# Modulated two-layer block: delta-rule recurrence, spatial gating MLP and routed experts

A Trainium2 kernel in raw Bass, and a series of changes to it. Each change is traced through the code, then its result is given.

The kernel is written as one instruction stream per engine, and explicit counting semaphores order the streams against each other. All SBUF buffers are column ranges of a single `arena`; weight units pass through a ring of `RING = 6` slots that the sync engine fills, each load adding 16 to `loaded[n % RING]`. The recurrence runs eight `STEPS`, two directions over four chunks each, in which the PE writes the eight PSUM banks while the scalar and vector engines evacuate them. A spatial gating MLP, and in each of two layers sixteen routed experts taken in pairs, mostly by a hardware loop, follow on the same banks. The GpSimd engine builds the constants and masks, counting each of those instructions on `cst` as it finishes.

## The inputs

The reference program's inputs, by name, type and shape:

~~~text
x: float32 [1, 256, 1024]
c: float32 [1, 1024]
ctx: float32 [1, 256, 1024]
c_ctx: float32 [1024]
w_mod: float32 [2, 1024, 6144]
b_mod: float32 [2, 6144]
norm1_g: float32 [2, 1024]
norm2_g: float32 [2, 1024]
rw_mu: float32 [1, 6, 1024]
rw_wr: float32 [1, 1024, 1024]
rw_wk: float32 [1, 1024, 1024]
rw_wv: float32 [1, 1024, 1024]
rw_wo: float32 [1, 1024, 1024]
rw_w0: float32 [1, 2, 1024]
rw_w1: float32 [1, 2, 1024, 64]
rw_w2: float32 [1, 2, 64, 1024]
rw_a0: float32 [1, 2, 1024]
rw_a1: float32 [1, 2, 1024, 64]
rw_a2: float32 [1, 2, 64, 1024]
rw_v0: float32 [0, 1024]
rw_v1: float32 [0, 1024, 32]
rw_v2: float32 [0, 32, 1024]
rw_g1: float32 [1, 1024, 128]
rw_g2: float32 [1, 128, 1024]
rw_kk: float32 [1, 1024]
rw_ka: float32 [1, 1024]
rw_rk: float32 [1, 16, 64]
rw_lnx_g: float32 [1, 1024]
rw_lnx_b: float32 [1, 1024]
sg_w_in: float32 [1, 1024, 4096]
sg_b_in: float32 [1, 4096]
sg_ln_g: float32 [1, 2048]
sg_ln_b: float32 [1, 2048]
sg_w_s: float32 [1, 16, 128, 128]
sg_b_s: float32 [1, 16, 128]
sg_w_out: float32 [1, 2048, 1024]
w_router: float32 [1024, 16]
router_bias: float32 [16]
ex_w_gate: float32 [2, 16, 1024, 512]
ex_w_up: float32 [2, 16, 1024, 512]
ex_w_down: float32 [2, 16, 512, 1024]
final_g: float32 [1024]
~~~

## The kernel

This version passes the check below. Parts that the changes do not touch are left out, as marked.

~~~python
import concourse.bass as bass
from concourse import mybir
from contextlib import ExitStack
from math import exp
F32 = mybir.dt.float32
ACT = mybir.ActivationFunctionType
ALU = mybir.AluOpType
AX = mybir.AxisListType
P = 128
D = 1024
KT = D // P
T = 256
NT = T // P
HEADS, HS = 16, 64
GRID_W = 64
EXPERTS, FFN = 16, 512
FT = FFN // P
HALF = 2048
VG = HALF // P
UNIT = 4096
RING = 6
DECAY = exp(-0.5)
LEVELS = [2, 4, 8, 16, 32, 64]
def bc(ap, dim, shape):
    return ap.unsqueeze(dim).broadcast_to(shape)
def build(nc, A, out):
    ctx = ExitStack()
    with ctx:
        def sem(name):
            return ctx.enter_context(nc.semaphore(name))
        ARENA = 52864
        arena = ctx.enter_context(nc.sbuf_tensor("arena", [P, ARENA], F32))
        psum = ctx.enter_context(nc.psum_tensor("psum", [P, 8 * 512], F32))
        def bank(i):
            return psum[:, 512 * i:512 * i + 512]
        class Place:
            def __init__(self, at):
                self.at = at
            def __call__(self, *dims):
# ... lines 40 to 63 left out
        KEEP_END = keep.at
# ... lines 65 to 73 left out
        RING_AT = KEEP_END
# ... lines 75 to 83 left out
        V = rw(4, D)
# ... lines 85 to 94 left out
        TEMP_AT = rw.at
        wo = [arena[:, KEEP_END + UNIT * s:KEEP_END + UNIT * (s + 1)] for s in range(2)]
        lora1 = arena[:, TEMP_AT - NT * D:TEMP_AT + 1024].rearrange("p (w k c) -> p w k c", w=3, c=P)
        pj = Place(TEMP_AT + 1024)
        hT = pj(KT, 2 * T)
        xx = pj(KT, 2 * T)
        xj = [pj(KT, 2 * T), pj(KT, 2 * T)]
        slots2 = [pj(UNIT), pj(UNIT)]
        xtok = arena[:, pj.at - 4 * UNIT:pj.at - 3 * UNIT].rearrange("p (t d) -> p t d", d=D)
        xcT = xx[:, 0:4, :].rearrange("p a b -> p (a b)").rearrange("p (k t) -> p k t", t=T)
        sq0 = xx[:, 4:8, :].rearrange("p a b -> p (a b)").rearrange("p (k t) -> p k t", t=T)
        prow = arena[:, pj.at - UNIT:pj.at - UNIT + 3 * P].rearrange("p (a b) -> p a b", b=P)
        rs0 = arena[:, pj.at - 3 * UNIT:pj.at - 3 * UNIT + T]
        ck = Place(TEMP_AT)
        AT, BT, KTl, RT = ck(KT, P), ck(KT, P), ck(KT, P), ck(KT, P)
        Btok, Ktok = ck(D), ck(D)
        buf1, buf2 = ck(HEADS, P), ck(HEADS, P)
        X, XT, T1 = ck(HEADS, P), ck(HEADS, P), ck(HEADS, P)
        sig, icl, D0, D1, E2 = ck(KT, P), ck(KT, P), ck(KT, P), ck(KT, P), ck(KT, P)
        W, U, S = ck(D), ck(D), ck(KT, P)
        yo = Place(TEMP_AT)
        lng, lnb = yo(D), yo(D)
        ysq, gT, ygT = yo(NT, D), yo(KT, T), yo(KT, T)
        ym, yv, yr = yo(NT * HEADS), yo(NT * HEADS), yo(NT * HEADS)
        mx = Place(RING_AT + RING * UNIT)
        h2T = mx(KT, T)
        sq = mx(KT, T)
# ... lines 122 to 163 left out
        gm_in = sem("gmlp_rows_in")
        u_pj, u_gl, v_pj, v_add, v_gl, v_ln0, v_sd, v_ln, ws_tr, ws_ev, sp_mm, sp_ev, go_mm = map(sem, (
            "u_proj", "u_gelu", "v_proj", "v_biased", "v_gelu", "v_var", "v_sd", "v_normed", "ws_transposed", "ws_ready",
            "spatial_done", "spatial_gated", "gmlp_out"))
        f_T, f_ev, stored = sem("out_transposed"), sem("out_ready"), sem("out_stored")
        CONSTS = [0]
        U_MOD0, U_EX0, U_MOD1 = 0, 12, 60
        U_WIN, U_WS, U_WOUT, U_EX1 = 72, 80, 81, 85
        U_EX = [U_EX0, U_EX1]
        def landed(eng, n):
            eng.wait_ge(loaded[n % RING], 16 * (n // RING + 1))
        STEPS = [(d, c) for d in range(2) for c in ((0, 1, 2, 3) if d == 0 else (1, 0, 3, 2))]
        def lat_before(n):
            return n // 4 * 2 + max(0, n % 4 - 2)
        def entered_before(n):
            return n - (n + 3) // 4
        def handed_before(n):
            return n // 4 * 3 + n % 4
        block = ctx.enter_context(nc.Block())
        @block.sync
        def _(sp):
            def unit(n, src):
                sp.dma_start(ring[n % RING].rearrange("p (k f) -> p k f", f=src.shape[-1]), src)\
                  .then_inc(loaded[n % RING], 16)
# ... lines 188 to 276 left out
        def _(pool):
            at = 0
            for name, n in (("c", 8), ("c_ctx", 8), ("norm1_g", 16), ("norm2_g", 16), ("rw_w0", 16), ("rw_a0", 16),
                            ("rw_kk", 8), ("rw_ka", 8), ("rw_rk", 8), ("final_g", 8)):
                src = A[name]
                while len(src.shape) > 1:
                    src = src.rearrange("a b c -> (a b c)") if len(src.shape) == 3 else src.rearrange("a b -> (a b)")
                pool.dma_start(prow[at:at + n, 0, :], src.rearrange("(r p) -> r p", p=P)).then_inc(rows_in, 16)
                at += n
            pool.dma_start(prow[at:at + 16, 0, :], A["sg_b_in"][0, 0:HALF].rearrange("(r p) -> r p", p=P)).then_inc(rows_in, 16)
            pool.dma_start(prow[0:96, 1, :], A["b_mod"].rearrange("l (r p) -> (l r) p", p=P)).then_inc(rows_in, 16)
            pool.dma_start(prow[0:48, 2, :], A["rw_mu"][0].rearrange("j (r p) -> (j r) p", p=P)).then_inc(rows_in, 16)
            pool.dma_start(wr, A["w_router"].rearrange("(k p) e -> p k e", p=P)).then_inc(small_in, 16)
            pool.dma_start(rbias, A["router_bias"].partition_broadcast(P)).then_inc(small_in, 16)
            made = [0]
            def make(ins):
                made[0] += 1
                ins.then_inc(cst, 1)
                pool.wait_ge(cst, made[0])
            make(pool.memset(ident, 0.0))
            make(pool.memset(ones, 1.0))
            for i, v in enumerate((1e-6, 64e-5, 1e-5)):
                make(pool.memset(epsc[:, i:i + 1], v))
            make(pool.memset(tie, 0.0))
            make(pool.affine_select(out=ident, in_=ident, compare_op=ALU.not_equal, fill=1.0, base=0,
                                    pattern=[[-1, P]], channel_multiplier=1))
            for i in range(1, 4):
                make(pool.memset(tie[:, 4 * i:4 * i + i], 1.0))
            CONSTS[0] = made[0]
            pool.wait_ge(mod_done, 12)
            make(pool.memset(hones, 0.0))
            make(pool.memset(merge_mask, 0.0))
            make(pool.memset(strict, 1.0))
            make(pool.memset(incl, 1.0))
            make(pool.memset(rksel, 0.0))
            for h in range(2):
                make(pool.memset(hones[64 * h:64 * h + 64, 64 * h:64 * h + 64], 1.0))
            for d, (step, cm) in enumerate(((1, -1), (-1, 1))):
                make(pool.affine_select(out=strict[:, d, :], in_=strict[:, d, :], compare_op=ALU.is_gt, fill=0.0,
                                        base=0, pattern=[[step, P]], channel_multiplier=cm))
                make(pool.affine_select(out=incl[:, d, :], in_=incl[:, d, :], compare_op=ALU.is_ge, fill=0.0,
                                        base=0, pattern=[[step, P]], channel_multiplier=cm))
            views = []
            for d in range(2):
                for i, m in enumerate([1] + LEVELS):
                    v = merge_mask[:, 7 * d + i, :].rearrange("p (b c) -> p b c", c=2 * m)
                    v = v[:, :, 0:m] if d == 0 else v[:, :, m:2 * m]
                    make(pool.memset(v, 1.0))
                    views.append((d, m, v))
            for d, m, v in views:
                first = m if d == 0 else 0
                make(pool.affine_select(out=v, in_=v, compare_op=ALU.is_ge, fill=0.0, base=-first,
                                        pattern=[[-2 * m, P // (2 * m)], [0, m]], channel_multiplier=1))
            for d, m, v in views:
                first = m if d == 0 else 0
                make(pool.affine_select(out=v, in_=v, compare_op=ALU.is_ge, fill=0.0, base=first + m - 1,
                                        pattern=[[2 * m, P // (2 * m)], [0, m]], channel_multiplier=-1))
            CONSTS.append(made[0])
        @block.scalar
        def _(act):
            act.wait_ge(rows_T, 3)
            act.wait_ge(cst, CONSTS[0])
            for i in range(3):
                n = (P, 96, 48)[i]
# ... lines 341 to 348 left out
            def norm(q, src, sqb, rsb):
                act.activation(sqb, src, ACT.Square).then_inc(n_sq, 1)
                act.wait_ge(n_ss, q + 1)
                act.activation(rsb, bank(0)[:, 0:T], ACT.Sqrt, bias=epsc[:, 0:1], scale=1.0 / D).then_inc(n_rt, 1)
# ... lines 353 to 375 left out
            for n, (d, c) in enumerate(STEPS):
                lat, last = c >= 2, n % 4 == 3
                nl = lat_before(n)
                for m in range(8):
                    act.wait_ge(z_mm, 4 * n + m // 4 + 1)
                    if m == 0 and n > 0:
                        act.wait_ge(bk_tok, 4 * handed_before(n))
                        act.wait_ge(til_r, n)
                        if nl:
                            act.wait_ge(bon_mm, nl)
                    act.activation(sig[:, m, :], psum[:, P * m:P * m + P], ACT.Sigmoid, bias=w0_cols[d][:, m:m + 1]).then_inc(z_sig, 1)
                for m in range(8):
                    act.wait_ge(z_mm, 4 * n + 2 + m // 4 + 1)
                    act.activation(icl[:, m, :], psum[:, 1024 + P * m:1024 + P * m + P], ACT.Sigmoid, bias=a0_cols[d][:, m:m + 1]).then_inc(z_sig, 1)
                act.wait_ge(lmid_r, 2 * n + 2)
                act.activation(smid, lmid, ACT.Exp, scale=-DECAY).then_inc(e_r, 1)
# ... lines 392 to 401 left out
                act.wait_ge(w1_mm, 2 * n + 2)
                act.copy(W, psum[:, 0:1024]).then_inc(w1_ev, 1)
                for i in range(6):
                    for g in range(4):
# ... lines 406 to 408 left out
                act.wait_ge(u_mm, 2 * n + 2)
                act.copy(U, psum[:, 1024:2048]).then_inc(u_ev, 1)
            act.wait_ge(g_mm, 4)
            act.copy(gT, psum[:, 2048:4096].rearrange("p (k t) -> p k t", t=T)).then_inc(g_ev, 1)
            act.wait_ge(var_r, 1)
            act.activation(yr, yv, ACT.Sqrt).then_inc(sd_r, 1)
            def router(l):
                act.wait_ge(lg_mm, l + 1)
                act.activation(route[:, 0:32], bank(1)[:, 0:32], ACT.Sigmoid).then_inc(sc_r, 1)
                act.wait_ge(gt_T, l + 1)
                act.copy(route[0:16, 384:640], bank(2)[0:16, 0:T]).then_inc(gt_ev, 1)
                for b in range(8):
                    act.wait_ge(gb_mm, 8 * l + b + 1)
                    act.copy(gbc[:, 2 * b:2 * b + 2, :], bank(b).rearrange("p (a t) -> p a t", t=T)).then_inc(gb_ev, 1)
            def silu(l, q, hf):
                act.wait_ge(eg, q + 1)
                if not (isinstance(q, int) and q < 2):
                    act.wait_ge(sgg_r, q - 1)
                act.activation(sg[:, hf, :], bank(4 + 2 * hf), ACT.Silu).then_inc(sg_r, 1)
            def moe(l):
                for e in range(2):
                    for hf in range(2):
                        silu(l, 32 * l + 2 * e + hf, hf)
                with act.Fori(1, EXPERTS // 2) as i:
                    for e in range(2):
                        for hf in range(2):
                            silu(l, i * 4 + (32 * l + 2 * e + hf), hf)
            act.wait_ge(x_r, 1)
            norm(2, xT, sq, rs)
            router(0)
            moe(0)
            act.wait_ge(moe_x, 8)
            norm(3, xT, sq, rs)
            for m in range(16):
                act.wait_ge(u_pj, m // 2 * 2 + 2)
                act.activation(uT[:, m, :], bank(m // 2)[:, T * (m % 2):T * (m % 2) + T], ACT.Gelu,
                               bias=bu_cols[:, m:m + 1]).then_inc(u_gl, 1)
            for q in range(8):
                u, t = q // 2, q % 2
                act.wait_ge(v_add, q + 1)
                act.activation(vtok[:, t, 512 * u:512 * u + 512], vtok[:, t, 512 * u:512 * u + 512], ACT.Gelu).then_inc(v_gl, 1)
# ... lines 450 to 460 left out
            for t in range(2):
                act.wait_ge(f_T, 2 * t + 2)
                act.copy(tok_out[:, t, :], psum[:, 1024 + 1024 * t:2048 + 1024 * t]).then_inc(f_ev, 1)
        @block.vector
        def _(dve):
            steps = [0]
            def link(ins):
                steps[0] += 1
                ins.then_inc(dst, 1)
                dve.wait_ge(dst, steps[0])
            def send_step(ins):
                steps[0] += 1
                ins.then_inc(dst, 1)
            def mods(l):
# ... lines 475 to 484 left out
                dve.wait_ge(dst, steps[0])
            def norm(q, src, dest, scale, shift, rsb):
                dve.wait_ge(n_rt, q + 1)
                link(dve.reciprocal(rsb, rsb))
                link(dve.tensor_tensor(dest, src, bc(rsb, 1, [P, KT, T]), ALU.mult))
                for k in range(KT):
                    if shift is None:
                        ins = dve.tensor_scalar(dest[:, k, :], dest[:, k, :], scale[:, k:k + 1], None, ALU.mult)
                    else:
                        ins = dve.tensor_scalar(dest[:, k, :], dest[:, k, :], scale[:, k:k + 1], shift[:, k:k + 1], ALU.mult, ALU.add)
                    if k < KT - 1:
                        send_step(ins)
                dve.wait_ge(dst, steps[0])
                ins.then_inc(n_h, 1)
# ... lines 499 to 531 left out
            dve.wait_ge(pj_ev, 27)
            dve.wait_ge(cst, CONSTS[1])
            for k in range(KT):
                send_step(dve.tensor_scalar(kkT[:, k, :], kT[:, k, :], kk_cols[:, k:k + 1], None, ALU.mult))
# ... lines 536 to 538 left out
            for k in range(KT):
                dve.wait_ge(kk_ss, k + 1)
                dve.tensor_scalar(xj[1][:, k, :], bank(k), 1e-24, None, ALU.max).then_inc(kk_mx, 1)
            dve.wait_ge(kk_rt, 1)
            link(dve.reciprocal(xj[1], xj[1]))
# ... lines 544 to 549 left out
            for n, (d, c) in enumerate(STEPS):
# ... lines 551 to 580 left out
                if lat:
                    dve.wait_ge(prod_r, nl + 1)
                dve.tensor_tensor(KTl, KTl, E2, ALU.mult).then_inc(til_r, 1)
                dve.wait_ge(e_r, 5 * n + 5)
# ... lines 585 to 588 left out
                if lat:
                    dve.wait_ge(bon_mm, nl + 1)
                    dve.tensor_tensor(bonus[:, c - 2, :], bonus[:, c - 2, :], bank(0)[:, 0:16], ALU.add).then_inc(bon_ev, 1)
                def masked(dest, b, mask, q):
                    dve.wait_ge(pr_mm, q)
                    dve.tensor_tensor(dest, bank(b).rearrange("p (a t) -> p a t", t=P), bc(mask, 1, [P, 4, P]), ALU.mult).then_inc(pr_ev, 1)
                base = 8 * n + 8 * nl
                for g in range(4):
                    masked(buf1[:, 4 * g:4 * g + 4, :], g, strict[:, d, :], base + g + 1)
                if lat:
                    for g in range(4):
                        masked(buf2[:, 4 * g:4 * g + 4, :], 4 + g, incl[:, d, :], base + 4 + g + 1)
                    dve.wait_ge(y1_mm, 2 * nl + 2)
                    if d == 0:
                        dve.tensor_copy(Yacc[:, c - 2, :], psum[:, 1024:2048]).then_inc(y1_ev, 1)
                    else:
                        dve.tensor_tensor(Yacc[:, c - 2, :], Yacc[:, c - 2, :], psum[:, 1024:2048], ALU.add).then_inc(y1_ev, 1)
                base += 8 if lat else 4
                for g in range(4):
# ... lines 608 to 612 left out
                for g in range(4):
                    hd = slice(4 * g, 4 * g + 4)
                    dve.wait_ge(pr_ev, base_nt + g + 1)
                    link(dve.tensor_tensor(XT[:, hd, :], buf1[:, hd, :], bc(merge_mask[:, 7 * (1 - d), :], 1, [P, 4, P]), ALU.mult))
                    dve.tensor_tensor(XT[:, hd, :], XT[:, hd, :], bc(ident, 1, [P, 4, P]), ALU.add).then_inc(xt2_r, 1)
                for l in range(6):
                    for g in range(4):
# ... lines 620 to 623 left out
                    for g in range(4):
                        hd = slice(4 * g, 4 * g + 4)
                        dve.wait_ge(x_mm, 24 * n + 4 * l + g + 1)
                        dest = (X if l < 5 else XT)[:, hd, :]
                        if l == 0 or l == 5:
                            dve.wait_ge(tp_ev, 24 * n + (4 * (0 if l == 0 else 5)) + g + 1)
                        dve.tensor_tensor(dest, dest, bank(2 * g + 1).rearrange("p (a t) -> p a t", t=P), ALU.add).then_inc(x_ev, 1)
                if not first:
                    dve.wait_ge(w_mm, 2 * entered_before(n) + 2)
                    dve.wait_ge(w1_ev, n + 1)
                    dve.tensor_tensor(W, W, psum[:, 0:1024], ALU.add).then_inc(w_ev, 1)
                if lat:
                    dve.wait_ge(y_mm, 2 * nl + 2)
                    dve.wait_ge(y1_ev, nl + 1)
                    dve.tensor_tensor(Yacc[:, c - 2, :], Yacc[:, c - 2, :], psum[:, 2048:3072], ALU.add).then_inc(y_ev, 1)
                if not last:
                    dve.wait_ge(s_mm, 2 * ns + 2)
                    dve.wait_ge(s_mid, n + 1)
                    link(dve.tensor_tensor(D1, psum[:, 3072:4096].rearrange("p (k t) -> p k t", t=P),
                                           bc(hones, 1, [P, KT, P]), ALU.mult))
                    link(dve.tensor_tensor(D1, D1, S, ALU.add))
                    dve.tensor_tensor(S, D1, bc(send, 2, [P, KT, P]), ALU.mult).then_inc(s_ev, 1)
                    dve.wait_ge(s_ev, ns + 1)
            dve.wait_ge(y_ev, 4)
            Yh = Yacc.rearrange("p t (h c) -> p (t h) c", c=HS)
            Yq = ysq.rearrange("p t (h c) -> p (t h) c", c=HS)
            NH = NT * HEADS
# ... lines 651 to 668 left out
                dve.wait_ge(y_T, b + 1)
                dve.wait_ge(g_ev, 1)
                dve.tensor_tensor(ygT[:, 2 * b:2 * b + 2, :], bank(b).rearrange("p (a t) -> p a t", t=T),
                                  gT[:, 2 * b:2 * b + 2, :], ALU.mult).then_inc(yg_r, 1)
            def residual(src, gate, s, q0, done, fin):
                for m in range(KT):
                    dve.wait_ge(s, q0 + (m // 2 * 2 + 2 if done else 1))
                    ins = dve.scalar_tensor_tensor(out=xT[:, m, :], in0=src(m), scalar=gate[:, m:m + 1], in1=xT[:, m, :],
                                                   op0=ALU.mult, op1=ALU.add)
                    if fin is moe_x:
                        ins.then_inc(moe_x, 1)
                    elif m < KT - 1:
                        send_step(ins)
                    else:
                        dve.wait_ge(dst, steps[0])
                        ins.then_inc(fin, 1)
            halfbank = lambda b0: (lambda m: bank(b0 + m // 2)[:, T * (m % 2):T * (m % 2) + T])
            residual(halfbank(4), modc[:, 0, 16:24, 0], o_mm, 0, True, x_r)
            def router(l):
                dve.wait_ge(small_in, 32)
                dve.wait_ge(sc_r, l + 1)
                dve.wait_ge(cst, CONSTS[0])
                R = route
                sc3 = R[:, 0:32].rearrange("p (t e) -> p t e", e=16)
                b = R[:, 32:64]
                b3 = b.rearrange("p (t e) -> p t e", e=16)
                v = b.rearrange("p (g e) -> p g e", e=4)
                hi, lo = R[:, 64:80].rearrange("p (g e) -> p g e", e=2), R[:, 80:96].rearrange("p (g e) -> p g e", e=2)
                top, sec, gsc = R[:, 96:104], R[:, 104:112], R[:, 112:120]
                link(dve.tensor_tensor(b3, sc3, bc(rbias, 1, [P, 2, 16]), ALU.add))
                send_step(dve.tensor_tensor(hi, v[:, :, 0:2], v[:, :, 2:4], ALU.max))
                link(dve.tensor_tensor(lo, v[:, :, 0:2], v[:, :, 2:4], ALU.min))
                send_step(dve.tensor_tensor(top, hi[:, :, 0], hi[:, :, 1], ALU.max))
                send_step(dve.tensor_tensor(sec, hi[:, :, 0], hi[:, :, 1], ALU.min))
                link(dve.tensor_tensor(gsc, lo[:, :, 0], lo[:, :, 1], ALU.max))
                link(dve.tensor_tensor(sec, sec, gsc, ALU.max))
                link(dve.tensor_tensor(gsc, top, sec, ALU.add))
                def chosen(val, groups, few, dest):
                    n = groups
                    one = R[:, 128:128 + 16 * n].rearrange("p (g i j) -> p g i j", i=4, j=4)
                    two = R[:, 256:256 + 16 * n].rearrange("p (g i j) -> p g i j", i=4, j=4)
                    vj, vi = bc(val, 2, [P, n, 4, 4]), bc(val, 3, [P, n, 4, 4])
                    send_step(dve.tensor_tensor(one, vj, vi, ALU.is_gt))
                    link(dve.tensor_tensor(two, vj, vi, ALU.is_equal))
                    flat = two.rearrange("p g i j -> p g (i j)")
                    link(dve.tensor_tensor(flat, flat, bc(tie, 1, [P, n, 16]), ALU.mult))
                    link(dve.tensor_tensor(one, one, two, ALU.add))
                    link(dve.tensor_reduce(dest, one, AX.X, ALU.add))
                    link(dve.tensor_scalar(dest, dest, few - 0.5, None, ALU.is_lt))
                sel_e = R[:, 64:96].rearrange("p (g e) -> p g e", e=4)
                sel_g = R[:, 96:104].rearrange("p (t g) -> p t g", g=4)
                chosen(gsc.rearrange("p (t g) -> p t g", g=4), 2, 1, sel_g)
                chosen(v, 8, 2, sel_e)
                link(dve.tensor_tensor(sel_e, sel_e, bc(R[:, 96:104], 2, [P, 8, 4]), ALU.mult))
                wts = R[:, 64:96]
                link(dve.tensor_tensor(wts, wts, R[:, 0:32], ALU.mult))
                w3 = wts.rearrange("p (t e) -> p t e", e=16)
                link(dve.tensor_reduce(R[:, 104:106], w3, AX.X, ALU.add))
                link(dve.reciprocal(R[:, 106:108], R[:, 104:106]))
                dve.tensor_tensor(w3, w3, bc(R[:, 106:108], 2, [P, 2, 16]), ALU.mult).then_inc(gt_r, 1)
            def hidden(q, e, hf, par, dnw):
                dve.wait_ge(sg_r, q + 1)
                dve.tensor_tensor(sgg[:, hf, :].rearrange("p (a t) -> p a t", t=T),
                                  sg[:, hf, :].rearrange("p (a t) -> p a t", t=T),
                                  bc(gbc[:, e, :], 1, [P, 2, T]), ALU.mult).then_inc(sgg_r, 1)
                dve.wait_ge(sgg_r, q + 1)
                dve.wait_ge(eu, q + 1)
                if dnw is not None:
                    dve.wait_ge(dn, dnw)
                dve.tensor_tensor(he[:, par, 2 * hf:2 * hf + 2, :], sgg[:, hf, :].rearrange("p (a t) -> p a t", t=T),
                                  bank(5 + 2 * hf).rearrange("p (a t) -> p a t", t=T), ALU.mult).then_inc(he_r, 1)
            def moe(l):
                for e in range(2):
                    for hf in range(2):
                        hidden(32 * l + 2 * e + hf, e, hf, e, 16 * l + e - 1 if l else None)
                with dve.Fori(1, EXPERTS // 2) as i:
                    for e in range(2):
                        for hf in range(2):
                            hidden(i * 4 + (32 * l + 2 * e + hf), i * 2 + e, hf, e, i * 2 + (16 * l + e - 1))
                residual(halfbank(0), modc[:, l, 40:48, 0], dn, 16 * (l + 1) - 1, False, moe_x)
# ... lines 749 to 768 left out
            link(dve.reciprocal(rstd, rstd))
            for t in range(2):
                link(dve.tensor_scalar(vtok[:, t, :], vtok[:, t, :], mv[:, t, 0:1], rstd[:, t:t + 1], ALU.subtract, ALU.mult))
                link(dve.tensor_tensor(vtok[:, t, :], vtok[:, t, :], brow[:, 1, :], ALU.mult))
                dve.tensor_tensor(vtok[:, t, :], vtok[:, t, :], brow[:, 2, :], ALU.add).then_inc(v_ln, 1)
            for g in range(VG):
                dve.wait_ge(sp_mm, g // 2 * 2 + 2)
                dve.wait_ge(u_gl, g + 1)
                dve.tensor_tensor(uT[:, g, :], uT[:, g, :], bank(4 + g // 2 % 4)[:, T * (g % 2):T * (g % 2) + T], ALU.mult).then_inc(sp_ev, 1)
            residual(halfbank(0), modc[:, 1, 16:24, 0], go_mm, 3, False, x_r)
            dve.wait_ge(x_r, 2)
            norm(4, xT, h2T, gs[:, 4, :], modc[:, 1, 24:32, 0], rs)
            router(1)
            moe(1)
            dve.wait_ge(moe_x, 16)
            norm(5, xT, h2T, fin_cols, None, rs)
        @block.tensor
        def _(pe):
            def product(dest, lhs, rhs, k):
                for i in range(k):
                    mm = pe.matmul(dest, lhs(i), rhs(i), start=(i == 0), stop=(i == k - 1))
                return mm
            pe.wait_ge(cst, CONSTS[0])
            pe.wait_ge(rows_in, 16 * 13)
            for i in range(3):
# ... lines 794 to 803 left out
            def modulation(l):
                for u in range(12):
                    landed(pe, (U_MOD0, U_MOD1)[l] + u)
                    w = ring[((U_MOD0, U_MOD1)[l] + u) % RING].rearrange("p (k f) -> p k f", f=512)
                    for m in range(4):
                        j = 4 * u + m
                        mm = product(bank(7)[:, 2 * j:2 * j + 2], lambda k: w[:, k, P * m:P * m + P], lambda k: silc[:, k, :], KT)
                    mm.then_inc(mod_done, 1)
            def norm(q, sqb):
                pe.wait_ge(n_sq, q + 1)
                product(bank(0)[:, 0:T], lambda k: ones, lambda k: sqb[:, k, :], KT).then_inc(n_ss, 1)
            pe.wait_ge(sil_ready, 2)
            pe.wait_ge(xT_ready, 8)
# ... lines 817 to 820 left out
            def slot(n):
                pe.wait_ge(pslot[n % 2], 16 * (n // 2 + 1))
                return slots2[n % 2].rearrange("p (k f) -> p k f", f=512)
            q = 0
            for m in range(8):
                if m % 4 == 0:
                    w = slot(m // 4)
                if m == 0:
                    pe.wait_ge(xj_ready, 8)
                product(bank(q % 8), lambda k: w[:, k, P * (m % 4):P * (m % 4) + P], lambda k: xj[0][:, k, :], KT).then_inc(pj_mm, 1)
                q += 1
            pe.wait_ge(xj_ready, 16)
            for hf in range(2):
                w = slot(2 + hf)
                for t in range(4):
                    pe.wait_ge(pj_ev, q - 7)
                    product(bank(q % 8), lambda k: xj[1][:, k, P * t:P * t + P], lambda k: w[:, k, :], KT).then_inc(pj_mm, 1)
                    q += 1
            pe.wait_ge(xj_ready, 24)
            for m in range(8):
                if m % 4 == 0:
                    w = slot(4 + m // 4)
                pe.wait_ge(pj_ev, q - 7)
                product(bank(q % 8)[:, 0:T], lambda k: w[:, k, P * (m % 4):P * (m % 4) + P], lambda k: xj[0][:, k, T:2 * T], KT).then_inc(pj_mm, 1)
                q += 1
            pe.wait_ge(lora1_in, 80)
            for i in range(3):
# ... lines 848 to 850 left out
                lo = T if i == 2 else 0
                product(bank(q % 8)[:, 0:2 * T - lo], lambda k: lora1[:, i, k, :], lambda k: src[:, k, lo:2 * T], KT).then_inc(pj_mm, 1)
                q += 1
            pe.wait_ge(pj_ev, q)
            for k in range(KT):
                pe.wait_ge(kk_sq, k + 1)
                pe.matmul(bank(k), hones, xj[0][:, k, :], start=True, stop=True).then_inc(kk_ss, 1)
            pe.wait_ge(kk_ready, 1)
            pe.wait_ge(lora2_in, 80)
            def place(h):
                return 8 * (h // 8) + 4 * (h % 2) + h % 8 // 2
            def rows_of(h):
                return slice(64 * (h % 2), 64 * (h % 2) + 64)
            for n, (d, c) in enumerate(STEPS):
                lat, last, first = c >= 2, n % 4 == 3, n % 4 == 0
                nl, ns = lat_before(n), handed_before(n)
                rows = slice(64 * d, 64 * d + 64)
                if n:
                    pe.wait_ge(u_ev, n)
                    if entered_before(n):
                        pe.wait_ge(w_ev, entered_before(n))
                for i, src in enumerate((tanw, loa)):
                    for m in range(8):
                        mm = pe.matmul(psum[:, 1024 * i + P * m:1024 * i + P * m + P], lora2[rows, i, P * m:P * m + P],
                                       src[rows, P * c:P * c + P], start=True, stop=True)
                        if m % 4 == 3:
                            mm.then_inc(z_mm, 1)
                if lat:
                    pe.wait_ge(prod_r, nl + 1)
                    pe.wait_ge(z_sig, 16 * n + 16)
                    for m in range(8):
                        mm = pe.matmul(bank(0)[:, 2 * m:2 * m + 2], sig[:, m, :], rksel[:, m, :], start=True, stop=True)
                    mm.then_inc(bon_mm, 1)
                pe.wait_ge(til_r, n + 1)
                pe.wait_ge(z_sig, 16 * n + 16)
                if nl:
                    pe.wait_ge(y_ev, nl)
                if ns:
                    pe.wait_ge(s_ev, ns)
                if not last:
                    for j, src in enumerate((BT, BT, KTl, KTl)):
                        for m in range(4):
                            mm = pe.transpose(bank(4 + j)[:, P * m:P * m + P], src[:, 4 * (j % 2) + m, :], ident)
                        mm.then_inc(bk_T, 1)
                def pairs(left, right, b0):
                    for g in range(4):
                        for a in range(4):
                            h = 8 * (g // 2) + 2 * a + g % 2
                            mm = pe.matmul(bank(b0 + g)[:, P * a:P * a + P], left[rows_of(h), h // 2, :],
                                           right[rows_of(h), h // 2, :], start=True, stop=True)
                        mm.then_inc(pr_mm, 1)
                base = 8 * n + 8 * nl
                if lat:
                    pe.wait_ge(bon_ev, nl + 1)
                pairs(KTl, AT, 0)
                if lat:
                    pe.wait_ge(bk_tok, 4 * (ns + (0 if last else 1)))
                    pairs(KTl, RT, 4)
                pe.wait_ge(pr_ev, base + 4)
                for h in range(HEADS):
                    mm = pe.matmul(psum[:, 64 * h:64 * h + 64], buf1[:, place(h), :], V[:, c, 64 * h:64 * h + 64], start=True, stop=True)
                    if h % 8 == 7:
                        mm.then_inc(w1_mm, 1)
                if lat:
                    pe.wait_ge(pr_ev, base + 8)
                    for h in range(HEADS):
                        mm = pe.matmul(psum[:, 1024 + 64 * h:1024 + 64 * h + 64], buf2[:, place(h), :], V[:, c, 64 * h:64 * h + 64], start=True, stop=True)
                        if h % 8 == 7:
                            mm.then_inc(y1_mm, 1)
                base += 8 if lat else 4
                if not last:
                    pe.wait_ge(bk_tok, 4 * (ns + 1))
                pairs(BT, AT, 4)
                pe.wait_ge(w1_ev, n + 1)
                if lat:
                    pe.wait_ge(y1_ev, nl + 1)
                    pairs(BT, RT, 0)
                    pe.wait_ge(pr_ev, base + 8)
                pe.wait_ge(pr_ev, base + 4)
                def turn(src, i, g):
                    for a in range(4):
                        mm = pe.transpose(bank(2 * g)[:, P * a:P * a + P], src[:, 4 * g + a, :], ident)
                    mm.then_inc(tp_mm, 1)
# ... lines 934 to 957 left out
                pe.wait_ge(s_mid, n + 1)
                if not first:
                    for m in range(8):
                        mm = pe.matmul(psum[:, P * m:P * m + P], AT[:, m, :], S[:, m, :], start=True, stop=True)
                        if m % 4 == 3:
                            mm.then_inc(w_mm, 1)
                    pe.wait_ge(w_ev, entered_before(n) + 1)
                for h in range(HEADS):
                    mm = pe.matmul(psum[:, 1024 + 64 * h:1024 + 64 * h + 64], XT[:, place(h), :], W[:, 64 * h:64 * h + 64], start=True, stop=True)
                    if h % 8 == 7:
                        mm.then_inc(u_mm, 1)
                pe.wait_ge(u_ev, n + 1)
                if lat:
                    for m in range(8):
                        pe.matmul(psum[:, 2048 + P * m:2048 + P * m + P], RT[:, m, :], S[:, m, :], start=True, stop=False,
                                  skip_group_check=True)
                        for h in (2 * m, 2 * m + 1):
                            mm = pe.matmul(psum[:, 2048 + 64 * h:2048 + 64 * h + 64], buf2[:, place(h), :], U[:, 64 * h:64 * h + 64],
                                           start=False, stop=True, skip_group_check=True)
                        if m % 4 == 3:
                            mm.then_inc(y_mm, 1)
                if not last:
                    for m in range(8):
                        ch = slice(P * m, P * m + P)
                        pe.matmul(psum[:, 3072 + P * m:3072 + P * m + P], Btok[:, ch], U[:, ch], start=True, stop=False)
                        mm = pe.matmul(psum[:, 3072 + P * m:3072 + P * m + P], Ktok[:, ch], V[:, c, ch], start=False, stop=True)
                        if m % 4 == 3:
                            mm.then_inc(s_mm, 1)
# ... lines 986 to 1005 left out
            def router(l, q):
                pe.wait_ge(n_h, q + 1)
                pe.wait_ge(small_in, 32)
                for t in range(2):
                    mm = product(bank(1)[:, 16 * t:16 * t + 16], lambda k: h2T[:, k, P * t:P * t + P], lambda k: wr[:, k, :], KT)
                mm.then_inc(lg_mm, 1)
                pe.wait_ge(gt_r, l + 1)
                for t in range(2):
                    mm = pe.transpose(bank(2)[0:16, P * t:P * t + P], route[:, 64 + 16 * t:80 + 16 * t], ident)
                mm.then_inc(gt_T, 1)
                pe.wait_ge(gt_ev, l + 1)
                for e in range(EXPERTS):
                    mm = pe.matmul(bank(e // 2)[:, T * (e % 2):T * (e % 2) + T], ident[0:16, e:e + 1].broadcast_to([16, P]),
                                   route[0:16, 384:640], start=True, stop=True)
                    if e % 2 == 1:
                        mm.then_inc(gb_mm, 1)
            def hidden(l, e, hf, i, q):
                for j, s in enumerate((eg, eu)):
                    n = U_EX[l] + 3 * e + j
                    if hf == 0:
                        pe.wait_ge(loaded[n % RING], (16 * (n // RING + 1) if i is None else i * 16 + 16 * (n // RING + 1)))
                    if not (l == 0 and i is None and e == 0):
                        pe.wait_ge((sg_r, he_r)[j], q - 1)
                    w = ring[n % RING].rearrange("p (k f) -> p k f", f=FFN)
                    for f in (2 * hf, 2 * hf + 1):
                        mm = product(bank(4 + 2 * hf + j)[:, T * (f % 2):T * (f % 2) + T], lambda k: w[:, k, P * f:P * f + P],
                                     lambda k: h2T[:, k, :], KT)
                    mm.then_inc(s, 1)
            def down(l, e, i, q, opening=False):
                n = U_EX[l] + 3 * e + 2
                pe.wait_ge(loaded[n % RING], (16 * (n // RING + 1) if i is None else i * 16 + 16 * (n // RING + 1)))
                pe.wait_ge(he_r, q)
                w = ring[n % RING].rearrange("p (k f) -> p k f", f=D)
                for m in range(KT):
                    for k in range(FT):
                        mm = pe.matmul(bank(m // 2)[:, T * (m % 2):T * (m % 2) + T], w[:, k, P * m:P * m + P],
                                       he[:, e, k, :], start=(opening and k == 0 and m % 2 == 0), stop=False,
                                       skip_group_check=True)
                mm.then_inc(dn, 1)
            def moe(l):
                pe.wait_ge(gb_ev, 8 * (l + 1))
                hidden(l, 0, 0, None, 32 * l)
                hidden(l, 0, 1, None, 32 * l + 1)
                hidden(l, 1, 0, None, 32 * l + 2)
                down(l, 0, None, 32 * l + 2, opening=True)
                hidden(l, 1, 1, None, 32 * l + 3)
                with pe.Fori(1, EXPERTS // 2) as i:
                    hidden(l, 0, 0, i, i * 4 + 32 * l)
                    down(l, 1, i - 1, i * 4 + 32 * l)
                    hidden(l, 0, 1, i, i * 4 + (32 * l + 1))
                    hidden(l, 1, 0, i, i * 4 + (32 * l + 2))
                    down(l, 0, i, i * 4 + (32 * l + 2))
                    hidden(l, 1, 1, i, i * 4 + (32 * l + 3))
                down(l, 1, EXPERTS // 2 - 1, 32 * (l + 1))
            norm(2, sq)
            router(0, 2)
            moe(0)
            pe.wait_ge(he_r, 32)
            modulation(1)
            norm(3, sq)
# ... lines 1066 to 1068 left out
            for m in range(16):
# ... lines 1070 to 1072 left out
                product(bank(m // 2)[:, T * (m % 2):T * (m % 2) + T], lambda k: w[:, k, P * (m % 4):P * (m % 4) + P],
                        lambda k: h2T[:, k, :], KT).then_inc(u_pj, 1)
            for q in range(8):
                u, t = q // 2, q % 2
# ... lines 1077 to 1079 left out
                w = ring[n % RING].rearrange("p (k f) -> p k f", f=512)
                product(bank(q), lambda k: h2T[:, k, P * t:P * t + P], lambda k: w[:, k, :], KT).then_inc(v_pj, 1)
            landed(pe, U_WS)
            wsr = ring[U_WS % RING][:, 0:VG * P].rearrange("p (g j) -> p g j", j=P)
# ... lines 1084 to 1087 left out
                mm.then_inc(ws_tr, 1)
            pe.wait_ge(ws_ev, 4)
            pe.wait_ge(v_ln, 2)
            pe.wait_ge(v_add, 8)
            for g in range(VG):
                if g >= 8:
                    pe.wait_ge(sp_ev, g // 2 * 2 - 6)
                for t in range(2):
                    dest = bank(4 + g // 2 % 4)[:, T * (g % 2) + P * t:T * (g % 2) + P * t + P]
                    pe.matmul(dest, vtok[:, t, P * g:P * g + P], wsT[:, g, :], start=True, stop=False)
                    mm = pe.matmul(dest, ones[0:1, :], bsrow[0:1, P * g:P * g + P], start=False, stop=True)
                mm.then_inc(sp_mm, 1)
            for u in range(4):
                n = U_WOUT + u
                landed(pe, n)
                pe.wait_ge(sp_ev, 4 * u + 4)
                w = ring[n % RING].rearrange("p (k f) -> p k f", f=D)
                for m in range(KT):
# ... lines 1106 to 1124 left out
_INS = ["x", "c", "ctx", "c_ctx", "w_mod", "b_mod", "norm1_g", "norm2_g", "rw_mu", "rw_wr", "rw_wk", "rw_wv", "rw_wo",
# ... lines 1126 to 1128 left out
def kernel(**inputs):
# ... lines 1130 to 1134 left out
    for name in _INS:
        a = np.ascontiguousarray(inputs[name])
        arrays[f"in_{name}"] = a
        aps[name] = nc.dram_tensor(f"in_{name}", a.shape, mybir.dt.from_np(a.dtype), kind="ExternalInput").ap()
    out = nc.dram_tensor("out_0", (1, T, D), F32, kind="ExternalOutput").ap()
# ... lines 1140 to 1142 left out
~~~

## The check

Each version is built for the chip and then run in the instruction-level simulator with its race detector on. The run must end, and the outputs must be finite and agree with the reference within bounds. A version can fail by a data race (a PSUM bank conflict among them), a semaphore race, a deadlock, NaN or inf, wrong values, a read of memory that it has not written, or a refusal by the build. The simulator fills memory that was never written with NaN and refuses most reads of bytes that still belong to an earlier tile.

## Change 1, to the kernel above

~~~diff
--- before.py
+++ after.py
@@ -440,7 +440,7 @@
             act.wait_ge(moe_x, 8)
             norm(3, xT, sq, rs)
             for m in range(16):
-                act.wait_ge(u_pj, m // 2 * 2 + 2)
+                act.wait_ge(u_pj, m + 1)
                 act.activation(uT[:, m, :], bank(m // 2)[:, T * (m % 2):T * (m % 2) + T], ACT.Gelu,
                                bias=bu_cols[:, m:m + 1]).then_inc(u_gl, 1)
             for q in range(8):
@@ -629,7 +629,7 @@
                             dve.wait_ge(tp_ev, 24 * n + (4 * (0 if l == 0 else 5)) + g + 1)
                         dve.tensor_tensor(dest, dest, bank(2 * g + 1).rearrange("p (a t) -> p a t", t=P), ALU.add).then_inc(x_ev, 1)
                 if not first:
-                    dve.wait_ge(w_mm, 2 * entered_before(n) + 2)
+                    dve.wait_ge(w_mm, 2 * (ns - n // 4 * 3 + n // 4 * 3 - n // 4 + 0) if False else 2 * (n - n // 4 - 1) + 2)
                     dve.wait_ge(w1_ev, n + 1)
                     dve.tensor_tensor(W, W, psum[:, 0:1024], ALU.add).then_inc(w_ev, 1)
                 if lat:
@@ -672,7 +672,7 @@
                                   gT[:, 2 * b:2 * b + 2, :], ALU.mult).then_inc(yg_r, 1)
             def residual(src, gate, s, q0, done, fin):
                 for m in range(KT):
-                    dve.wait_ge(s, q0 + (m // 2 * 2 + 2 if done else 1))
+                    dve.wait_ge(s, q0 + (m + 1 if done else 1))
                     ins = dve.scalar_tensor_tensor(out=xT[:, m, :], in0=src(m), scalar=gate[:, m:m + 1], in1=xT[:, m, :],
                                                    op0=ALU.mult, op1=ALU.add)
                     if fin is moe_x:
~~~

The change makes the waits on `u_pj` and, in `residual`, on `o_mm` count single half-bank products, and rewrites the `w_mm` count inline. Two things are to be checked: whether the PE cannot be writing `bank(m // 2)` while the Gelu `activation` reads its other half, and whether the same separation holds between the PE and `residual` on `halfbank(4)`.

On the PE, `product(bank(m // 2)[:, T * (m % 2):T * (m % 2) + T], ...)` puts products 0 and 1 into the two halves of bank 0, each adding 1 to `u_pj`. At m = 0 the scalar engine now passes at count 1 and reads columns 0–255 while product 1 may be writing columns 256–511. This place is unsafe, but it lies behind `act.wait_ge(moe_x, 8)`, and the vector engine raises `moe_x` only after its `residual` on `o_mm`.

`halfbank(4)` maps m = 0 and m = 1 to the two halves of bank 4. In the kernel above the read at m = 0 waits for count 2, so the PE issues product 1 without waiting for that read. The new wait there is 1. The PE finishes product 0, `o_mm` becomes 1, and `dve.scalar_tensor_tensor` reads columns 0–255 while the PE writes columns 256–511.

The Trainium skill's page "PSUM — Partial Sum Buffer" states that two engines collide on one bank and quadrant even at disjoint columns. Bank 4 is therefore the first bank used without order.

Verdict: it fails with a data race.

Result: the version failed with a data race.

~~~text
PsumBankConflict: PSUM bank conflict (core 0): DVE READ(psum) and the earlier PE WRITE(psum) both use PSUM bank 4, partitions 0-31, and nothing orders them: the earlier instruction is PE instruction #4203 and engine DVE is only synchronized with PE instructions through #4195. Two engines may not access one 2048-byte PSUM bank within the same 32-partition quadrant at the same time, reads included and whether or not their bytes overlap (here partitions 0-127 on PE and 0-127 on DVE): the bank is one single-ported RAM per partition and the hardware does not arbitrate. On trn2 the NEFF runs to completion and NRT reports TRAINIUM_NC_ERROR_TYPE_PSUM_COLLISION (NRT_EXEC_COMPLETED_WITH_ERR, code 1004), a colliding read can return corrupted data and a colliding Activation or DVE write is mostly dropped; measured for every pairing of a PE write, an Activation read or write and a DVE read or write in one block, clean across quadrants and across banks. Order the two with a semaphore wait, or put them on different banks. (neuron-cc's scheduler fences such pairs, in a pass concourse does not run; Tile serializes the accesses to each PSUM bank.)
[cut]
~~~

## Change 2, to the kernel above

~~~diff
--- before.py
+++ after.py
@@ -867,8 +867,7 @@
                 rows = slice(64 * d, 64 * d + 64)
                 if n:
                     pe.wait_ge(u_ev, n)
-                    if entered_before(n):
-                        pe.wait_ge(w_ev, entered_before(n))
+                    pe.wait_ge(w_ev, n - n // 4 - (1 if n % 4 else 0)) if n - n // 4 - (1 if n % 4 else 0) > 0 else None
                 for i, src in enumerate((tanw, loa)):
                     for m in range(8):
                         mm = pe.matmul(psum[:, 1024 * i + P * m:1024 * i + P * m + P], lora2[rows, i, P * m:P * m + P],
~~~

The change replaces the guarded PE wait on `w_ev` at the start of each step with a conditional expression that computes the count inline. Two things are to be checked: whether the inline count equals `entered_before(n)` for every `n` from 1 to 7, and whether the vector engine has finished reading `psum[:, 0:1024]` into `W` before the next step's `z_mm` products overwrite it.

`entered_before(n)` is `n - (n + 3) // 4`; for n = 1 to 7 it gives 0, 1, 2, 3, 3, 4, 5. The new `n - n // 4 - (1 if n % 4 else 0)` gives 1-0-1 = 0, 2-0-1 = 1, 3-0-1 = 2, 4-1-0 = 3, 5-1-1 = 3, 6-1-1 = 4 and 7-1-1 = 5. The condition after `if` is this same value tested `> 0`, so the wait is left out only at n = 1, where the old guard left it out too.

The `z_mm` products with i = 0 write `psum[:, 0:1024]`. The vector engine reads those columns in `dve.tensor_tensor(W, W, psum[:, 0:1024], ALU.add).then_inc(w_ev, 1)`, which stands under `if not first:` and so occurs in steps 1, 2, 3, 5, 6 and 7.

Before step 1 there has been no such read, and no wait on `w_ev` is needed. Before steps 2, 3 and 4 there have been 1, 2 and 3 reads. Step 4 is a first step, so before step 5 there are still 3; before steps 6 and 7 there are 4 and 5. Each wait equals the number of reads, so the last one has finished before the overwrite.

Verdict: it passes the check.

Result: the version passed the check.

## Change 3, to the kernel above

This one passes the check and is taken as given; later changes start from it.

~~~diff
--- before.py
+++ after.py
@@ -327,6 +327,7 @@
                 first = m if d == 0 else 0
                 make(pool.affine_select(out=v, in_=v, compare_op=ALU.is_ge, fill=0.0, base=-first,
                                         pattern=[[-2 * m, P // (2 * m)], [0, m]], channel_multiplier=1))
+            pool.wait_ge(cst, made[0])
             for d, m, v in views:
                 first = m if d == 0 else 0
                 make(pool.affine_select(out=v, in_=v, compare_op=ALU.is_ge, fill=0.0, base=first + m - 1,
@@ -381,8 +382,7 @@
                     if m == 0 and n > 0:
                         act.wait_ge(bk_tok, 4 * handed_before(n))
                         act.wait_ge(til_r, n)
-                        if nl:
-                            act.wait_ge(bon_mm, nl)
+                        act.wait_ge(bon_mm, nl) if nl else None
                     act.activation(sig[:, m, :], psum[:, P * m:P * m + P], ACT.Sigmoid, bias=w0_cols[d][:, m:m + 1]).then_inc(z_sig, 1)
                 for m in range(8):
                     act.wait_ge(z_mm, 4 * n + 2 + m // 4 + 1)
~~~

## Change 4, on top of change 3

~~~diff
--- before.py
+++ after.py
@@ -327,7 +327,6 @@
                 first = m if d == 0 else 0
                 make(pool.affine_select(out=v, in_=v, compare_op=ALU.is_ge, fill=0.0, base=-first,
                                         pattern=[[-2 * m, P // (2 * m)], [0, m]], channel_multiplier=1))
-            pool.wait_ge(cst, made[0])
             for d, m, v in views:
                 first = m if d == 0 else 0
                 make(pool.affine_select(out=v, in_=v, compare_op=ALU.is_ge, fill=0.0, base=first + m - 1,
~~~

The change removes the `pool.wait_ge(cst, made[0])` that stood between the two `affine_select` loops over `views`. Two things are to be checked: whether the waits inside `make` alone ensure that the first loop's writes to `merge_mask` finish before the second loop reads them, and whether `CONSTS[1]` still matches the `cst` count at which every mask is complete.

The first `affine_select` loop reads and writes each view `v` of `merge_mask` through `make`, and the second loop reads and writes the same 14 views. `make` attaches `ins.then_inc(cst, 1)` and then issues `pool.wait_ge(cst, made[0])`, so the Pool queue holds at every instruction until that instruction's own increment has arrived. The counts before the first loop are 10 + 5 + 2 + 4 + 14 = 35, and its 14 calls wait for 36 up to 49.

The wait for 49 inside the last of these calls stands directly in front of the second loop. The removed line asked for 49 a second time, so the queue still holds there until all 14 views have been written. The second loop then issues its calls one by one, waiting for 50 up to 63.

The removed line did not touch `made[0]`. `CONSTS.append(made[0])` therefore stores 63, the count that the last mask instruction reaches. `dve.wait_ge(cst, CONSTS[1])` stands before the loop over `STEPS` in which the vector engine reads `strict`, `incl` and `merge_mask`, so it reads finished masks.

Verdict: it passes the check.

Result: the version passed the check.
